# A change to a kernel

A Trainium2 kernel in raw Bass. Each change is traced through the code before it is run; then its result is given, and at the end why.

## The inputs

From the reference program:

~~~python
D_MODEL = 1024
BATCH = 1
SEQ = 512
DEPTH = 2
SWA_Q_HEADS = 8
SWA_KV_HEADS = 2
SWA_HEAD_DIM = 64
WINDOW = 128
ROT_DIM = SWA_HEAD_DIM // 4
ROPE_THETA = 500000.0
GDN_HEADS = 4
GDN_HEAD_DIM = 128
CONV_K = 4
GDN_CHUNK = 64
RET_HEADS = 4
RET_QK_DIM = 256
RET_V_DIM = 512
RET_CHUNK = 128
XPOS_THETA = 10000.0
N_GROUPS = 4
EXPERTS_PER_GROUP = 8
N_EXPERTS = N_GROUPS * EXPERTS_PER_GROUP
TOP_K = 2
D_EXPERT = 512
MOE_BLOCK = 128
EPS = 1e-6
SWA_Q_W = SWA_Q_HEADS * SWA_HEAD_DIM
SWA_KV_W = SWA_KV_HEADS * SWA_HEAD_DIM
GDN_W = GDN_HEADS * GDN_HEAD_DIM
EVEN_SPLITS = (SWA_Q_W, SWA_KV_W, SWA_KV_W, 3 * GDN_W, GDN_W, GDN_HEADS, GDN_HEADS)
EVEN_IN = SWA_Q_W + 2 * SWA_KV_W + 4 * GDN_W + 2 * GDN_HEADS
EVEN_MIX = SWA_Q_W + GDN_W
RET_QK_W = RET_HEADS * RET_QK_DIM
RET_V_W = RET_HEADS * RET_V_DIM
ODD_SPLITS = (RET_QK_W, RET_QK_W, RET_V_W, RET_V_W)
ODD_IN = 2 * RET_QK_W + 2 * RET_V_W
ODD_MIX = RET_V_W
kernel_name = 'hybrid_swa_gdn_retention_hmoe'
def setup_inputs(seed: int = 0) -> dict:
    key = jax.random.key(seed)
    ks = jax.random.split(key, 24)
    f32 = jnp.float32
    n_even = (DEPTH + 1) // 2
    n_odd = DEPTH // 2
    def normal(k, shape, scale):
        return jax.random.normal(k, shape, f32) * scale
    def gain(k, shape):
        return 1.0 + 0.02 * jax.random.normal(k, shape, f32)
    dt = jnp.exp(jax.random.uniform(ks[5], (n_even, GDN_HEADS), f32, np.log(1e-3), np.log(1e-1)))
    return {
        'x': normal(ks[0], (BATCH, SEQ, D_MODEL), 1.0),
        'ln_mix_even': gain(ks[1], (n_even, D_MODEL)),
        'w_in_even': normal(ks[2], (n_even, D_MODEL, EVEN_IN), D_MODEL ** -0.5),
        'conv_w_even': normal(ks[3], (n_even, CONV_K, 3 * GDN_W), CONV_K ** -0.5),
        'a_log_even': jnp.log(jax.random.uniform(ks[4], (n_even, GDN_HEADS), f32, 1.0, 16.0)),
        'dt_bias_even': dt + jnp.log(-jnp.expm1(-dt)),
        'q_gain_even': gain(ks[6], (n_even, SWA_HEAD_DIM)),
        'k_gain_even': gain(ks[7], (n_even, SWA_HEAD_DIM)),
        'sinks_even': normal(ks[8], (n_even, SWA_Q_HEADS), 1.0),
        'gdn_gain_even': gain(ks[9], (n_even, GDN_HEAD_DIM)),
        'w_out_even': normal(ks[10], (n_even, EVEN_MIX, D_MODEL), EVEN_MIX ** -0.5),
        'ln_mix_odd': gain(ks[11], (n_odd, D_MODEL)),
        'w_in_odd': normal(ks[12], (n_odd, D_MODEL, ODD_IN), D_MODEL ** -0.5),
        'w_out_odd': normal(ks[13], (n_odd, ODD_MIX, D_MODEL), ODD_MIX ** -0.5),
        'ln_ffn': gain(ks[14], (DEPTH, D_MODEL)),
        'w_router_group': normal(ks[15], (DEPTH, D_MODEL, N_GROUPS), D_MODEL ** -0.5),
        'b_router_group': normal(ks[16], (DEPTH, N_GROUPS), 0.01),
        'w_router_expert': normal(ks[17], (DEPTH, D_MODEL, N_EXPERTS), D_MODEL ** -0.5),
        'b_router_expert': normal(ks[18], (DEPTH, N_EXPERTS), 0.01),
        'w_gate': normal(ks[19], (DEPTH, N_EXPERTS, D_MODEL, D_EXPERT), D_MODEL ** -0.5),
        'w_up': normal(ks[20], (DEPTH, N_EXPERTS, D_MODEL, D_EXPERT), D_MODEL ** -0.5),
        'w_down': normal(ks[21], (DEPTH, N_EXPERTS, D_EXPERT, D_MODEL), D_EXPERT ** -0.5),
    }
def setup_inputs(seed=0):
    import zlib
    import numpy as np
    out = dict(_drawn_inputs(seed))
    spreads = {}
    factors = {'k_gain_even': 2.751}
    for name, (base, spread) in spreads.items():
        noise = np.random.default_rng([zlib.crc32(name.encode()), seed]).standard_normal(out[name].shape)
        drawn = base * np.exp(spread * noise) if base else spread * noise
        out[name] = jnp.asarray(drawn.astype(out[name].dtype))
    for name, factor in factors.items():
        out[name] = (out[name] * factor).astype(out[name].dtype)
    return out
~~~

## The kernel

This version passes the check below. Parts that the changes do not touch are left out, as marked.

~~~python
from contextlib import ExitStack
import numpy as np
import concourse.bass as bass
from concourse import mybir
F32 = mybir.dt.float32
F32R = mybir.dt.float32r
I32 = mybir.dt.int32
ALU = mybir.AluOpType
ACT = mybir.ActivationFunctionType
AX = mybir.AxisListType.X
P = 128
D = 1024
SEQ = 512
NT = SEQ // P
KT = D // P
# ... lines 16 to 28 left out
def constants():
    i = np.arange(P)
    same = (i[:, None] // CH) == (i[None, :] // CH)
    even = {
        "ident": np.eye(P),
# ... lines 34 to 47 left out
    half = ADH // 8
# ... lines 49 to 70 left out
def program(nc, x, ln_mix_even, w_in_even, conv_w_even, a_log_even, dt_bias_even, q_gain_even, k_gain_even,
# ... lines 72 to 77 left out
    gains = (ln_mix_even, ln_mix_odd)
    ctx = ExitStack()
    with ctx:
        def sb(name, shape, dt=F32):
            return ctx.enter_context(nc.sbuf_tensor(name, shape, dt))
        def sem(name):
            return ctx.enter_context(nc.semaphore(name))
# ... lines 85 to 89 left out
        X = sb("X", [P, NT, D])
        XN, XN_r = sb_twin("XN", [P, NT, D])
        HT, HT_r = sb_twin("HT", [P, KT, SEQ])
        CE = sb("CE", [P, n_even])
        gmix = sb("gmix", [P, 2, KT])
        sumsq = sb("sumsq", [P, NT])
        rstd = sb("rstd", [P, NT])
        mhalf = sb("mhalf", [P, 64])
        WR = sb("WR", [P, KT, NR])
        br = sb("br", [P, NR])
        gcol = sb("gcol", [P, 2, KT])
        SCR_N = 12600
        CO_AT = SCR_N - n_odd
        SCR, SCR_r = sb_twin("SCR", [P, SCR_N])
        PARAMS = 16 * 7
        PB = [ctx.enter_context(nc.psum_tensor(f"bank{i}", [P, 512], F32)) for i in range(8)]
        def const(name):
            a, b = ce[name]
            return CE[:, a:b]
        ident, ones = const("ident"), const("ones")
        HTU = ring_r[:, 1, :].rearrange("p (k n) -> p k n", k=KT)
        HTU0 = ring_r[:, 4, :].rearrange("p (k n) -> p k n", k=KT)
        WU0 = ring_r[:, 5, :]
        WU = [ring_r[:, 5, :], ring_r[:, 0, :]]
        def split_mm(pe, out, lhs, rhs, first, last):
            for i, (a, b) in enumerate(((0, 0), (0, 1), (1, 0))):
                mm = pe.matmul(out, lhs[a], rhs[b], start=(first and i == 0), stop=(last and i == 2))
            return mm
        class Carve:
            def __init__(self, tensor, size):
                self.t, self.n, self.size = tensor, 0, size
            def __call__(self, n):
                a = self.n
                self.n += n
                assert self.n <= self.size, (self.n, self.size)
                return self.t[:, a:a + n]
        chunks = []
        def slot_of(c):
            return ring[:, c % RING, :]
        def k_rows(w, a, b):
            return w[:, a:b].rearrange("(p k) n -> p k n", p=P)
        w_e = w_in_even[0]
        c_kv = len(chunks)
        chunks.append([(lambda s: s[:, 0:KT * 264].rearrange("p (k n) -> p k n", k=KT)[:, :, 0:256], k_rows(w_e, 512, 768)),
                       (lambda s: s[:, 0:KT * 264].rearrange("p (k n) -> p k n", k=KT)[:, :, 256:264], k_rows(w_e, 2816, 2824))])
        c_q = len(chunks)
        chunks.append([(lambda s: s.rearrange("p (k n) -> p k n", k=KT), k_rows(w_e, 0, 512))])
        gdn_at = []
        for h in range(GH):
            if h == 2:
                chunks += [[]] * 4
            gdn_at.append(len(chunks))
            src = w_e[:, 768:2816].rearrange("(p k) (s n) -> p k s n", p=P, s=4)[:, :, :, h * GD:(h + 1) * GD]
            chunks.append([(lambda s, i=i: s.rearrange("p (k s n) -> p k s n", k=KT, s=4)[:, :, i, :], src[:, :, i, :]) for i in range(4)])
        chunks += [[]] * 2
        c_oute = len(chunks)
        for g in range(2):
            chunks.append([(lambda s: s.rearrange("p (k n) -> p k n", k=4),
                            w_out_even[0, g * 512:(g + 1) * 512, :].rearrange("(p k) n -> p k n", p=P))])
        c_moe = [len(chunks)]
        for i in range(NE // 2):
            chunks += [[None]] * 6
        w_o = w_in_odd[0]
        odd_w = {}
        for h in range(RH):
            src = w_o[:, 0:2048].rearrange("(p k) (s n) -> p k s n", p=P, s=2)[:, :, :, h * RQ:(h + 1) * RQ]
            odd_w["qk", h] = [(lambda s, i=i: s.rearrange("p (k s n) -> p k s n", k=KT, s=2)[:, :, i, :], src[:, :, i, :]) for i in range(2)]
            for name, base in (("v", 2048), ("z", 4096)):
                odd_w[name, h] = [(lambda s: s.rearrange("p (k n) -> p k n", k=KT), k_rows(w_o, base + h * RV, base + (h + 1) * RV))]
            odd_w["out", h] = [(lambda s: s.rearrange("p (k n) -> p k n", k=4),
                                w_out_odd[0, h * RV:(h + 1) * RV, :].rearrange("(p k) n -> p k n", p=P))]
        odd_order = [("qk", 0)]
        for h in range(RH):
            odd_order += [("v", h), ("z", h)] + ([("qk", h + 1)] if h < RH - 1 else []) + [("out", h)]
        odd_at = {}
        RAW = RING // 2
        for j, name in enumerate(odd_order):
            if j and j % RAW == 0:
                chunks += [[]] * (RING - RAW)
            odd_at[name] = (j, len(chunks))
            chunks.append(odd_w[name])
        c_moe.append(len(chunks))
        for i in range(NE // 2):
            chunks += [[None]] * 6
# ... lines 174 to 181 stand in the diff
        ss_done, rstd_done, xn_done, tr_done, tr_out_a, tr_out_d = (sem(s) for s in (
            "ss_done", "rstd_done", "xn_done", "tr_done", "tr_out_a", "tr_out_d"))
        act_step, dve_step, pool_step = sem("act_step"), sem("dve_step"), sem("pool_step")
        S = {}
        def sg(name):
            if name not in S:
                S[name] = sem(name)
            return S[name]
        class Steps:
            def __init__(self, eng, s):
                self.eng, self.sem, self.n = eng, s, 0
            def __call__(self, ins):
                ins.then_inc(self.sem, 1)
                self.n += 1
            def wait(self):
                self.eng.wait_ge(self.sem, self.n)
            def then(self, ins):
                self(ins)
                self.wait()
        def alone(eng):
            eng.sem_inc(turns, 1)
        R_EVEN, R_MOE0, R_ODD, R_MOE1 = 8, 12, 12 + 32, 12 + 32 + 4
        TR_OUT = (0, 16, 20, 36, 40)
        NORM_BANKS = {0: ((0, 1, 2, 3), (0, 1, 2, 3)), 2: ((6, 7, 0, 1), (2, 3, 4, 5))}
        def x_wait(eng, ph, t):
            if ph == 0:
                eng.wait_ge(sg(f"x_in{t}"), 16)
            else:
                eng.wait_ge(resid, [0, 2 * (t + 1), R_EVEN + t + 1, R_ODD - 8 + 2 * (t + 1)][ph])
        def norm_act(act, ph):
            for t in range(NT):
                square_act(act, ph, t)
        def square_act(act, ph, t):
            x_wait(act, ph, t)
            act.activation(XN[:, t, :], X[:, t, :], ACT.Square, accum_out=sumsq[:, t:t + 1]).then_inc(ss_done, 1)
        def norm_at(ph, q, k):
            cols = (slice(None), k, slice(2 * q * P, 2 * (q + 1) * P))
            bank = PB[NORM_BANKS[ph][q][k // 2]][:, (k % 2) * 2 * P:(k % 2 + 1) * 2 * P]
# ... lines 220 to 226 stand in the diff
                at, bank, gain = norm_at(ph, q, k)
                act.wait_ge(tr_done, 8 * ph + 4 * q + k // 2 + 1)
                act.activation((HTU if ph else HTU0)[at], bank, ACT.Copy, scale=gain).then_inc(tr_out_a, 1)
        def norm_pool(pool, ph, step, tiles=range(NT)):
            for t in tiles:
                if ph and t == 0:
                    pool.wait_ge(*(moe_wait(0, "routed", 1) if ph == 2 else (xn_done, NT * (ph // 2 + 1))))
# ... lines 234 to 263 stand in the diff
        prm = s_(640 + 8 + 4 + 4 + 128)
        cwr, cw = s_(128), s_(48)
        qk_gain, sink_b, alog_b, dtb_b, gdn_gain = prm[:, 0:640], prm[:, 640:648], prm[:, 648:652], prm[:, 652:656], prm[:, 656:784]
        smalls = s_(400)
        sm_n = [0]
        def small(n):
            a = sm_n[0]
            sm_n[0] += n
            assert sm_n[0] <= 400
            return smalls[:, a:a + n]
        g_raw, g_abs, g_e, g_sp, g_val, beta, ea = (small(16) for _ in range(7))
        G_col, GL_col, kd_scale, eG = (small(16) for _ in range(4))
        mixed = s_.n
        A1 = s_(NT * 776).rearrange("p (t n) -> p t n", t=NT)
        qT = s_(4 * SEQ).rearrange("p (j n) -> p j n", j=4)
        kT = s_(SEQ)
        SC = s_(AH * 256).rearrange("p (h n) -> p h n", h=AH)
        PT = s_(AH * 256).rearrange("p (h n) -> p h n", h=AH)
        rt = s_(4 * 320).rearrange("p (a n) -> p a n", a=4)
        a_ss, a_rs = small(40), small(40)
        a_max, a_nmax, a_sum, a_sink, a_rec = (small(8) for _ in range(5))
        QKv = A1[:, :, 0:640]
        sq_tmp = SCR[:, mixed + NT * 776:mixed + NT * 776 + NT * 640].rearrange("p (t n) -> p t n", t=NT)
        G_STAGES = dict(g_by_dve=("g_pre", "g_one", "g_gates", "g_left"), g_by_act=("g_exp", "g_ln"))
        def g_stage(name):
            by = next(k for k, v in G_STAGES.items() if name in v)
            return sg(by), G_STAGES[by].index(name) + 1
        WUQ = ring_r[:, 3, :]
        E_GDN, E_OUT, E_KVQ = 6, 6 + 4 * GH, 6
        def kvq_part(i):
            if i < 2:
                return c_kv, WU0, slice(i * KT * 132, (i + 1) * KT * 132)
            return c_q, WUQ, slice((i - 2) * SLOT // 4, (i - 1) * SLOT // 4)
        def split_kvq_act(act, i):
            c, up, a = kvq_part(i)
            act.wait_ge(w_landed[c], landed(c))
            act.copy(up[:, a], slot_of(c)[:, a]).then_inc(sg("e_upper"), 1)
        def split_kvq_dve(dve, i):
            c, up, a = kvq_part(i)
            dve.wait_ge(sg("e_upper"), i + 1)
            dve.tensor_tensor(ring_r[:, c, a], slot_of(c)[:, a], up[:, a].bitcast(F32), ALU.subtract).then_inc(sg("kvq_lower"), 1)
        def gdn_part(a, n):
            return a.rearrange("p (k s n) -> p k s n", k=KT, s=4)[:, :, n % 4, :]
        def split_gdn_act(act, n):
            if n >= 4 * GH:
                return
            h, i = n // 4, n % 4
            c = gdn_at[h]
            act.wait_ge(w_landed[c % RING], landed(c))
            if n < 4:
                act.wait_ge(sg("a_proj"), 4)
            else:
                act.wait_ge(*((sg("d_z"), h) if i == 3 else (sg("d_proj"), 3 * (h - 1) + i + 1)))
            act.copy(gdn_part(WU0, n), gdn_part(slot_of(c), n)).then_inc(sg("e_upper"), 1)
        def split_gdn_pool(pool, n):
            c = gdn_at[n // 4]
            pool.wait_ge(sg("e_upper"), E_GDN + n + 1)
            pool.tensor_tensor(gdn_part(ring_r[:, c % RING, :], n), gdn_part(slot_of(c), n), gdn_part(WU0, n).bitcast(F32), ALU.subtract).then_inc(sg("e_lower"), 1)
        def oute_part(i):
            return c_oute + i // 4, slice(i % 4 * SLOT // 4, (i % 4 + 1) * SLOT // 4)
        def split_oute_act(act, i):
            c, a = oute_part(i)
            act.wait_ge(sg("d_z"), GH)
            act.wait_ge(w_landed[c % RING], landed(c))
            act.copy(ring_r[:, 4 + i // 4, a], slot_of(c)[:, a]).then_inc(sg("e_upper"), 1)
        def attn_pe(pe):
            for n in range(8):
                c, t = (c_kv, n) if n < 4 else (c_q, n - 4)
                if n in (0, 2):
                    pe.wait_ge(tr_out_d, KT * (n // 2 + 1))
                if n >= 4:
                    pe.wait_ge(sg("a_proj_out"), n - 3)
                width = 264 if n < 4 else 512
                w = [a[:, 0:KT * width].rearrange("p (k n) -> p k n", k=KT) for a in (WU0 if n < 4 else WUQ, ring_r[:, c, :])]
                for k in range(KT):
                    if n % 4 == 0 and k % 2 == 0:
                        pe.wait_ge(sg("kvq_lower"), 1 + k // 4 if n == 0 else 3 + k // 2)
                    mm = split_mm(pe, PB[4 + n % 4][:, 0:width], [a[:, k, t * P:(t + 1) * P] for a in (HTU0, HT_r)], [a[:, k, :] for a in w], k == 0, k == KT - 1)
                mm.then_inc(sg("a_proj"), 1)
# ... lines 343 to 349 stand in the diff
            pe.wait_ge(sg("a_proj_out"), 8)
            for n in range(5):
                gproj_pe(pe, n)
            pe.wait_ge(sg("a_rope"), 1)
            pe.wait_ge(sg("d_conv_ready"), 1)
            for t in range(NT):
                b = PB[2 + t % 2]
                if t >= 2:
                    pe.wait_ge(sg("a_qt_out"), t - 1)
                for j in range(4):
                    pe.transpose(b[:, j * P:(j + 1) * P], QKv[:, t, j * P:(j + 1) * P], ident)
                pe.transpose(PB[6][:, t * P:(t + 1) * P], QKv[:, t, 512:640], ident).then_inc(sg("a_qt"), 1)
            for t in range(NT):
                if t == 0:
                    pe.wait_ge(sg("a_qt_out"), NT + 1)
                    pe.wait_ge(*g_stage("g_left"))
                lo = max(t - 1, 0) * P
                n = (t + 1) * P - lo
                if t:
                    pe.wait_ge(sg("a_masked"), 4 * t)
                for g in range(2):
                    for j in range(4):
                        h = 4 * g + j
                        mm = pe.matmul(PB[h // 2][:, (h % 2) * 256 + 256 - n:(h % 2) * 256 + 256], qT[64 * g:64 * g + 64, j, t * P:(t + 1) * P],
                                       kT[64 * g:64 * g + 64, lo:lo + n], start=True, stop=True)
                        if h % 2:
                            mm.then_inc(sg("a_scores"), 1)
                gproj_pe(pe, 5 + 3 * t)
                gproj_pe(pe, 6 + 3 * t)
                pe.wait_ge(sg("a_exp"), AH * (t + 1))
                for hp in range(4):
                    if hp == 1 or t + hp == 0:
                        g_left_bank(pe, 6 + 3 * t if hp else 2)
                    if hp >= 2:
                        pe.wait_ge(sg("a_pt_out"), 4 * t + hp - 1)
                    for h in (2 * hp, 2 * hp + 1):
                        for b in range(0 if t else 1, 2):
                            mm = pe.transpose(PB[4 + hp % 2][:, (h % 2) * 256 + b * P:(h % 2) * 256 + (b + 1) * P], SC[:, h, b * P:(b + 1) * P], ident)
                    mm.then_inc(sg("a_pt"), 1)
                for h in range(AH):
                    pe.wait_ge(sg("a_pt_out"), 4 * t + h // 2 + 1)
                    if t and h == 0:
                        pe.wait_ge(sg("a_y"), t)
                    for b in range(0 if t else 1, 2):
                        mm = pe.matmul(PB[6][:, h * 64:(h + 1) * 64], PT[:, h, b * P:(b + 1) * P],
                                       A1[:, t - 1 + b, 640 + 64 * (h // 4):704 + 64 * (h // 4)], start=(b == (0 if t else 1)), stop=(b == 1))
                mm.then_inc(sg("a_pv"), 1)
                gproj_pe(pe, 7 + 3 * t)
        def attn_act(act, step):
            for n in range(8):
                t = n % 4
                act.wait_ge(sg("a_proj"), n + 1)
                if n < 4:
                    act.copy(A1[:, t, 512:776], PB[4 + n % 4][:, 0:264]).then_inc(sg("a_proj_out"), 1)
                else:
                    act.copy(A1[:, t, 0:512].rearrange("p (j g d) -> p g j d", j=4, g=2),
                             PB[4 + n % 4][:, :].rearrange("p (g j d) -> p g j d", g=2, j=4)).then_inc(sg("a_proj_out"), 1)
                if n == 3:
                    for i in range(4):
                        split_gdn_act(act, i)
                    act.wait_ge(params_in, PARAMS)
                    act.wait_ge(*g_stage("g_pre"))
                    act.activation(g_e, g_abs, ACT.Exp, scale=-1.0)
                    act.activation(ea[:, 0:4], alog_b, ACT.Exp)
                    act.activation(beta.rearrange("p (t h) -> p t h", t=NT), A1[:, :, 772:776], ACT.Exp, scale=-1.0).then_inc(sg("g_by_act"), 1)
                    act.wait_ge(*g_stage("g_one"))
                    act.activation(g_sp, g_e, ACT.Ln).then_inc(sg("g_by_act"), 1)
            act.wait_ge(sg("a_proj_out"), 8)
            act.activation(sq_tmp, QKv, ACT.Square).then_inc(sg("a_sq"), 1)
            for n in range(5):
                gproj_act(act, n)
            for t in range(NT):
                act.wait_ge(sg("a_qt"), t + 1)
                act.copy(qT[:, :, t * P:(t + 1) * P], PB[2 + t % 2][:, :].rearrange("p (j q) -> p j q", j=4)).then_inc(sg("a_qt_out"), 1)
            act.copy(kT, PB[6][:, :]).then_inc(sg("a_qt_out"), 1)
            split_gdn_act(act, 8)
            for n in range(3):
                gsilu_act(act, n)
            for t in range(NT):
                act.wait_ge(sg("a_max"), t + 1)
# ... lines 430 to 447 left out
        def attn_dve(dve, step):
            dve.wait_ge(params_in, PARAMS)
            dve.wait_ge(consts_in, 16)
# ... lines 451 to 501 left out
            for t in range(NT):
# ... lines 503 to 521 left out
                dve.tensor_tensor(XN[:, t, 0:512].rearrange("p (h d) -> p h d", h=AH), PB[6][:, :].rearrange("p (h d) -> p h d", h=AH),
# ... lines 523 to 527 left out
        zs_at = lambda h: XN[:, :, 512 + h * GD:512 + (h + 1) * GD]
        def g_bank(n):
            return PB[(7, 5, 4, 7, 5)[n] if n < 5 else (7, 5, 7)[(n - 5) % 3]]
        def g_left_bank(eng, n):
            eng.wait_ge(*((sg("d_zs"), n // 4 + 1) if n % 4 == 3 else (sg("d_x"), 3 * (n // 4) + n % 4 + 1)))
# ... lines 533 to 607 left out
        def set_free(eng):
            eng.wait_ge(sg("a_y"), NT)
            eng.wait_ge(sg("d_z"), GH)
        def sq(bank, r, t, n=0):
            return bank[r, (n * NT + t) * HB:(n * NT + t + 1) * HB]
        def gdn_pe(pe):
# ... lines 614 to 628 left out
            def kv(h):
# ... lines 630 to 638 left out
                for s, b in zip((1, 2), kv_banks(h)):
                    for t in range(NT):
                        mm = pe.transpose(b[:, t * P:(t + 1) * P], cv[:, s, t * P:(t + 1) * P], ident)
# ... lines 642 to 699 left out
            def z_transposed(h):
                pe.wait_ge(sg("d_v_out"), nth(h, NT - 1, NT))
                pe.wait_ge(sg("d_zs"), h + 1)
                for t in range(NT):
                    mm = pe.transpose(heads[h].A[:, t * P:(t + 1) * P], zs_at(h)[:, t, :], ident)
# ... lines 705 to 990 left out
        def oute_pe(pe):
            pe.wait_ge(sg("d_y"), GH)
            for n in range(8):
# ... lines 994 to 996 left out
                for j in range(4):
                    mm = pe.transpose(PB[n % 4][:, j * P:(j + 1) * P], XN[:, t, g * 512 + j:(g + 1) * 512:4], ident)
# ... lines 999 to 1019 left out
        def oute_dve(dve):
# ... lines 1021 to 1026 left out
            for n in range(8):
                t, half = n // 2, n % 2
                dve.wait_ge(sg("m_out"), n + 1)
                xs = X[:, t, half * 512:(half + 1) * 512]
# ... lines 1031 to 1038 left out
        XG, XTt = s_(D), s_(D).rearrange("p (k n) -> p k n", k=KT)
        SIL, HHT = s_(512), s_(512)
        YU, YL = r32(s_(D)), r32(s_(D))
# ... lines 1042 to 1067 left out
        def over_done(l, name):
            return next(sg(f"m{l}_over_{eng}") for eng, stages in OVER.items() if name in stages)
# ... lines 1070 to 1081 left out
        def route_pool(pool, l):
# ... lines 1083 to 1085 left out
            pool.dma_start(WR[:, :, 0:NG], k_rows(w_router_group[l], 0, NG)).then_inc(router_in, 16)
            pool.dma_start(WR[:, :, NG:NR], k_rows(w_router_expert[l], 0, NE)).then_inc(router_in, 16)
            pool.dma_start(br[:, 0:NG], b_router_group[l:l + 1, :].to_broadcast([P, NG])).then_inc(router_in, 16)
            pool.dma_start(br[:, NG:NR], b_router_expert[l:l + 1, :].to_broadcast([P, NE])).then_inc(router_in, 16)
# ... lines 1090 to 1092 left out
        def raw_pe(pe, l, t):
# ... lines 1094 to 1100 left out
            for kk in range(2):
                for j in range(4):
                    mm = pe.transpose(raw_bank(t, kk)[:, j * P:(j + 1) * P], X[:, t, 4 * kk + j:D:KT], ident)
# ... lines 1104 to 1129 left out
        def raw_out(eng, copy, l, t, kk):
            ph = 2 * l + 1
            eng.wait_ge(tr_done, 8 * ph + 2 * t + kk + 1)
            if t >= 2:
                eng.wait_ge(*moe_wait(l, f"logits{t - 2}", 1))
# ... lines 1135 to 1139 left out
        def router_act(act, l):
            ph = 2 * l + 1
            act.wait_ge(*((sg("r_tr"), NT * RH) if l else (sg("m_tr"), 8)))
            def upper(t):
                act.wait_ge(rstd_done, NT * ph + t + 1)
                act.activation(by_parity(XNU[:, t, :]), by_pairs(X[:, t, :]), ACT.Copy, scale=rstd[:, t:t + 1]).then_inc(moe_sem(l, "xn_upper"), 1)
# ... lines 1146 to 1152 left out
        def router_gain(dve, l):
            dve.wait_ge(router_in, 64 * (l + 1))
            dve.wait_ge(gcol_in, 16)
            dve.tensor_tensor(WR[:, :, :], WR[:, :, :], gcol[:, l, :, None].to_broadcast([P, KT, NR]), ALU.mult).then_inc(moe_sem(l, "gain"), 1)
        def lower_dve(dve, l, t):
            dve.wait_ge(*moe_wait(l, "xn_upper", t + 1))
            dve.scalar_tensor_tensor(by_parity(XN_r[:, t, :]), by_pairs(X[:, t, :]), rstd[:, t:t + 1], by_parity(XNU[:, t, :].bitcast(F32)),
# ... lines 1160 to 1188 left out
        def route_dve(dve, l, step):
# ... lines 1190 to 1194 left out
            step.then(dve.tensor_tensor(LG, tg(R_BANK[:, 0:NT * NR]), bt(rstd[:, :], NR), ALU.mult))
# ... lines 1196 to 1250 left out
        def xt_mm(pe, g):
            for j in range(4):
                mm = pe.transpose(BX[g][:, j * P:(j + 1) * P], XG[:, g * 512 + j:(g + 1) * 512:4], ident)
# ... lines 1254 to 1257 left out
        def ot_mm(pe):
            for t in range(NT):
                mm = pe.transpose(BOT[:, t * P:(t + 1) * P], OHG[:, t, :], ident)
# ... lines 1261 to 1272 left out
        def ht_mm(pe):
            for j in range(4):
                mm = pe.transpose(BH[:, j * P:(j + 1) * P], SIL[:, j:512:4], ident)
# ... lines 1276 to 1294 left out
        def x_part(m):
            return X[:, m // 2, (m % 2) * 512:(m % 2) * 512 + 512]
# ... lines 1297 to 1302 left out
        def pairs_loop(eng, pair):
            pair(0, 0)
            pair(1, 1)
            with eng.Fori(1, PAIRS // 2 - 1) as q:
# ... lines 1307 to 1589 left out
        def experts_sp(sp, l):
            mats = (w_gate[l], w_up[l], w_down[l])
            def load(i, q):
                c = c_moe[l] + q
                sp.wait_ge(*(released[c - RING] if is_at(i, 0) else freed(l, q, i)))
                src = mats[q // 2].rearrange("e (p k) n -> p e (k n)", p=P)[:, one(2 * i + q % 2), :]
                sp.dma_start(slot_of(c), src.rearrange("p e n -> p (e n)"), max_dma_last_dim=4096).then_inc(w_landed[c % RING], 16)
            for q in range(6):
                load(0, q)
            with sp.Fori(1, PAIRS) as i:
                for q in range(6):
                    load(i, q)
        def overflow_sp(sp, l):
            ms = lambda n: moe_sem(l, n)
            mw = lambda n, v: moe_wait(l, n, v)
            sp.wait_ge(*mw("routed", 1))
            n_most = sp.value_load(cnt[0:1, 0:1], min_val=0, max_val=SEQ)
            with sp.If(n_most > SLOTS):
                sp.wait_ge(*mw("y", NE))
                with sp.Fori(1, SEQ // SLOTS) as b:
                    with sp.Fori(0, PAIRS) as i:
                        n = (b - 1) * PAIRS + i
                        for q, name in enumerate(("v_g0", "v_g1", "v_u0", "v_u1", "v_y0", "v_y1")):
                            src = (w_gate[l], w_up[l], w_down[l])[q // 2].rearrange("e (p k) n -> p e (k n)", p=P)[:, bass.ds(2 * i + q % 2, 1), :]
                            sp.dma_start(w_over(l), src.rearrange("p e n -> p (e n)"), max_dma_last_dim=4096).then_inc(ms("v_w"), 16)
                            sp.wait_ge(*over_wait(l, name, n))
                        alone(sp)
# ... lines 1617 to 1630 left out
        VO = XN[:, 0:2, :].rearrange("p a (b n) -> p (a b) n", b=2)
        ZS = XN[:, 2:4, :].rearrange("p a (b n) -> p (a b) n", b=2)
# ... lines 1633 to 1645 left out
        def split_lower(eng, j, qs=range(4)):
            c = odd_at[odd_order[j]][1]
            for q in qs:
                at = slice(q * SLOT // 4, (q + 1) * SLOT // 4)
                eng.wait_ge(sg("r_upper"), 4 * j + q + 1)
                eng.tensor_tensor(ring_r[:, c % RING, at], slot_of(c)[:, at], WU[j % 2][:, at].bitcast(F32), ALU.subtract).then_inc(sg("r_lower"), 1)
# ... lines 1652 to 1730 left out
        def ret_yt_pe(pe, h, t):
# ... lines 1732 to 1736 left out
            for j in range(4):
                mm = pe.transpose(PB[6 + t % 2][:, j * P:(j + 1) * P], OY[:, t, j:512:4], ident)
# ... lines 1739 to 1756 left out
        def ret_act(act, step):
            act.wait_ge(odd_in, 16)
# ... lines 1759 to 1789 left out
                split_lower(pool, at("z", h))
                split_lower(pool, at("qk", h + 1) if h < RH - 1 else at("out", h))
                pool.wait_ge(sg("r_o_out"), NT * (h + 1))
                step.then(pool.tensor_scalar(r_rs, r_ss, 1.0 / RV, EPS, ALU.mult, ALU.add))
                pool.tensor_tensor(r_rs, r_rs, mhalf[:, 0:NT], ALU.pow).then_inc(sg("r_rstd"), 1)
                if h < RH - 1:
                    split_lower(pool, at("out", h))
                    split_lower(pool, at("v", h + 1))
        def ret_dve(dve, step):
            dve.wait_ge(odd_in, 16)
            cs, sn = const_odd_("xcos"), const_odd_("xsin")
            def rotate(h, which):
                for s, R in which:
                    dve.wait_ge(sg("r_qk"), 2 * h + s + 1)
                    e_, o_ = PB[2 * s][:, :], PB[2 * s + 1][:, :]
                    step(dve.tensor_tensor(rtmp[0], e_, cs, ALU.mult))
                    step(dve.tensor_tensor(rtmp[1], o_, sn, ALU.mult))
                    step(dve.tensor_tensor(rtmp[2], o_, cs, ALU.mult))
                    step(dve.tensor_tensor(rtmp[3], e_, sn, ALU.mult))
                    step.wait()
                    step(dve.tensor_tensor(R[:, 0, :], rtmp[0], rtmp[1], ALU.subtract))
                    dve.tensor_tensor(R[:, 1, :], rtmp[2], rtmp[3], ALU.add).then_inc(sg("r_rot"), 1)
                    step.wait()
                    dve.wait_ge(sg("r_rot"), 2 * h + s + 1)
            def yt_lower(h, t):
                dve.wait_ge(sg("r_yt"), NT * h + t + 1)
                dve.tensor_tensor(YTl[:, t], PB[6 + t % 2][:, :].rearrange("p (j q) -> p j q", j=4), YTr[:, t].bitcast(F32), ALU.subtract).then_inc(sg("r_ytl"), 1)
            both = ((0, QR), (1, KR))
            rotate(0, both)
            for h in range(RH):
                for kt in range(NT):
                    dve.wait_ge(sg("r_in"), NT * h + (kt + 1 if kt < 2 else NT))
                    dve.tensor_tensor(ATr[kt], AT_BANK[kt], const_odd_(f"decay{h}")[:, 0:(NT - kt) * P], ALU.mult).then_inc(sg("r_at"), 1)
                dve.wait_ge(sg("r_rstd"), h + 1)
                for t in range(NT):
                    dve.wait_ge(sg("r_zs"), NT * h + t + 1)
                    dve.scalar_tensor_tensor(OY[:, t, :], OY[:, t, :], r_rs[:, t:t + 1], ZS[:, t, :], ALU.mult, ALU.mult).then_inc(sg("r_y"), 1)
                    if h == RH - 1 and t == 2:
                        yt_lower(h, 0)
                if h < RH - 1:
                    rotate(h + 1, both[0:1])
                for t in range(NT) if h < RH - 1 else range(1, NT):
                    yt_lower(h, t)
                if h < RH - 1:
                    rotate(h + 1, both[1:2])
                for n in range(8):
                    t, half = n // 2, n % 2
                    dve.wait_ge(sg("r_out"), 8 * h + n + 1)
                    xs = X[:, t, half * 512:(half + 1) * 512]
                    dve.wait_ge(resid, R_MOE0 + 8 * h)
                    dve.tensor_tensor(xs, xs, PB[4 + n % 2][:, :], ALU.add).then_inc(resid, 1)
                    if h == RH - 1:
                        if n == 1:
                            router_gain(dve, 1)
                        router_dve(dve, 1, n)
        released = {c_kv: (sg("a_proj"), 4), c_q: (sg("a_proj"), 8)}
        for h in range(GH):
            released[gdn_at[h]] = (sg("d_z"), h + 1)
        for h in (2, 3):
            released[gdn_at[h]] = (sg("d_y"), GH)
        for c in range(c_oute - 2, c_oute):
            released[c] = (sg("m_out"), 8)
        for g in range(2):
            released[c_oute + g] = (sg("m_out"), 8)
        for l in range(2):
            for i in range(PAIRS):
                for q in range(6):
                    released[c_moe[l] + 6 * i + q] = freed(l, q, i + 1)
        for j, name in enumerate(odd_order):
            released[odd_at[name][1]] = left[j]
        for c in range(c_moe[0] + 6 * PAIRS, c_moe[1]):
            if c not in released:
                released[c] = left[-1] if c % RING != 1 else left[odd_at["z", RH - 1][0]]
        stored = sem("stored")
        R_END = (0, R_EVEN, R_MOE0, R_ODD, R_MOE1)[upto]
        block = ctx.enter_context(nc.Block())
        @block.sync
        def _(sp):
            tokens = x[0].rearrange("(t p) d -> p t d", p=P)
            sp.dma_start(X[:, 0, :], tokens[:, 0, :]).then_inc(sg("x_in0"), 16)
# ... lines 1870 to 1875 stand in the diff
                    sp.wait_ge(sg("d_qd"), GH)
                elif c == gdn_at[1]:
                    sp.wait_ge(sg("a_proj"), 8)
                elif c >= RING:
                    sp.wait_ge(*released[c - RING])
                for dst, src in chunks[c]:
                    sp.dma_start(dst(slot_of(c)), src).then_inc(w_landed[c % RING], 16)
            for c in range(c_moe[0]):
                if chunks[c]:
# ... lines 1885 to 1890 stand in the diff
                for c in odd_chunks[0:RAW] if upto > 2 else ():
                    load(c)
                overflow_sp(sp, 0)
            if upto > 2:
                for c in odd_chunks[RAW:]:
                    load(c)
            if upto > 3:
                experts_sp(sp, 1)
                overflow_sp(sp, 1)
            for t in range(NT):
                sp.wait_ge(resid, R_END - NT + t + 1 if upto == 4 else R_END)
                sp.dma_start(out[0].rearrange("(t p) d -> p t d", p=P)[:, t, :], X[:, t, :]).then_inc(stored, 16)
            sp.wait_ge(stored, 16 * NT)
        @block.gpsimd
# ... lines 1905 to 1911 stand in the diff
                             (qk_gain[:, 512:640].rearrange("p (h d) -> p h d", h=AKV), k_gain_even[0:1, None, :].to_broadcast([P, AKV, ADH])),
                             (sink_b, sinks_even[0:1, :].to_broadcast([P, AH])),
                             (alog_b, a_log_even[0:1, :].to_broadcast([P, GH])),
                             (dtb_b, dt_bias_even[0:1, :].to_broadcast([P, GH])),
                             (gdn_gain, gdn_gain_even[0:1, :].to_broadcast([P, GD]))):
                pool.dma_start(dst, src).then_inc(params_in, 16)
            pool.dma_start(cwr[0:48, :], conv_w_even[0].rearrange("i (c n) -> (i c) n", n=P)).then_inc(params_in, 16)
            if upto > 1:
                route_pool(pool, 0)
            if upto > 1:
                pool.dma_start(gcol[:, :, :], ln_ffn.rearrange("l (p k) -> p l k", p=P)).then_inc(gcol_in, 16)
            for n in range(4):
                split_gdn_pool(pool, n)
            attn_pool(pool, step)
            for n in range(4, 4 * GH):
                split_gdn_pool(pool, n)
            gdn_pool(pool, step)
            if upto > 1:
                norm_pool(pool, 1, step)
                pool.wait_ge(*moe_wait(0, "logits3", 1))
                pool.dma_start(SCR[:, CO_AT:SCR_N], const_odd).then_inc(odd_in, 16)
            if upto > 2:
                if upto > 3:
                    route_pool(pool, 1)
                norm_pool(pool, 2, step)
                split_lower(pool, 1)
                ret_pool(pool, step)
            if upto > 3:
                norm_pool(pool, 3, step)
        @block.scalar
        def _(act):
            step = Steps(act, act_step)
            norm_act(act, 0)
            norm_act_out(act, 0, 0)
            for i in range(2):
                split_kvq_act(act, i)
            norm_act_out(act, 0, 1)
            for i in range(2, 6):
                split_kvq_act(act, i)
            attn_act(act, step)
            gdn_act(act, step)
            oute_act(act)
            for l in range(2):
                if upto > 2 * l + 1:
                    router_act(act, l)
                    route_act(act, l)
                    experts_act(act, l, step)
                if l == 0 and upto > 2:
                    norm_act(act, 2)
                    for q in range(2):
                        norm_act_out(act, 2, q)
                    split_act(act, 1)
                    ret_act(act, step)
        @block.vector
        def _(dve):
            step = Steps(dve, dve_step)
            for t in range(3):
                norm_dve(dve, 0, t)
            norm_dve_out(dve, 0, 0, range(2))
            norm_dve(dve, 0, 3)
            norm_dve_out(dve, 0, 0, range(2, KT))
            for i in range(2):
                split_kvq_dve(dve, i)
            norm_dve_out(dve, 0, 1, range(KT))
            for i in range(2, 6):
                split_kvq_dve(dve, i)
            attn_dve(dve, step)
            gdn_dve(dve, step)
            oute_dve(dve)
            for l in range(2):
                if upto > 2 * l + 1:
                    route_dve(dve, l, step)
                    experts_dve(dve, l, step)
                if l == 0 and upto > 2:
                    norm_dve(dve, 2, 2)
                    norm_dve_out(dve, 2, 0, range(2))
                    norm_dve(dve, 2, 3)
                    norm_dve_out(dve, 2, 0, range(2, KT))
                    norm_dve_out(dve, 2, 1, range(KT))
                    ret_dve(dve, step)
# ... lines 1992 to 2009 left out
def kernel(**inputs):
# ... lines 2011 to 2019 left out
    args.append(nc.dram_tensor("out_0_dram", (1, SEQ, D), F32, kind="ExternalOutput").ap())
# ... lines 2021 to 2023 left out
~~~

## The check

Each version is built for the chip and then run in the instruction-level simulator with its race detector on. The run must end, and the outputs must be finite and agree with the reference within bounds. A version can fail by a data race, a semaphore race, a deadlock, NaN or inf, wrong values, a read of memory that it has not written, or a refusal by the build. The simulator fills memory that was never written with NaN and refuses most reads of bytes that still belong to an earlier tile.

## Change 1, to the kernel above

~~~diff
--- before.py
+++ after.py
@@ -174,8 +174,9 @@
         def landed(c):
             return 16 * sum(len(chunks[d]) for d in range(c % RING, c + 1, RING))
         w_landed = [sem(f"w_landed{s}") for s in range(RING)]
-        ident_in, consts_in, params_in, odd_in, gain_in, router_in, gcol_in = (sem(s) for s in (
-            "ident_in", "consts_in", "params_in", "odd_in", "gain_in", "router_in", "gcol_in"))
+        ident_in, consts_in, params_in, odd_in, router_in, gcol_in = (sem(s) for s in (
+            "ident_in", "consts_in", "params_in", "odd_in", "router_in", "gcol_in"))
+        gain_in = [sem(f"gain_in{i}") for i in range(2)]
         mhalf_set = sem("mhalf_set")
         turns = sem("turns")
         resid = sem("resid")
@@ -220,7 +221,7 @@
             return cols, bank, gmix[:, ph // 2, k:k + 1]
         def norm_act_out(act, ph, q):
             if q == 0:
-                act.wait_ge(gain_in, 32)
+                act.wait_ge(gain_in[ph // 2], 16)
                 if ph:
                     act.wait_ge(*moe_wait(0, "y", NE))
             for k in range(KT):
@@ -234,30 +235,28 @@
                 pool.wait_ge(ss_done, NT * ph + t + 1)
                 step.then(pool.tensor_scalar(rstd[:, t:t + 1], sumsq[:, t:t + 1], 1.0 / D, EPS, ALU.mult, ALU.add))
                 pool.tensor_tensor(rstd[:, t:t + 1], rstd[:, t:t + 1], mhalf[:, 0:1], ALU.pow).then_inc(rstd_done, 1)
-        def gain_pool(pool):
-            for i in range(2):
-                pool.dma_start(gmix[:, i, :], gains[i][0].rearrange("(p k) -> p k", p=P)).then_inc(gain_in, 16)
-        def rstd_diag(t):
-            return XN[:, t, 0:P]
+        def gain_load(eng, i):
+            eng.dma_start(gmix[:, i, :], gains[i][0].rearrange("(p k) -> p k", p=P)).then_inc(gain_in[i], 16)
         def norm_dve(dve, ph, t):
-            if ph == 0 and t == 0:
-                dve.wait_ge(ident_in, 16)
-                dve.wait_ge(gain_in, 32)
             dve.wait_ge(rstd_done, NT * ph + t + 1)
-            dve.tensor_scalar(rstd_diag(t), ident, rstd[:, t:t + 1], None, ALU.mult).then_inc(xn_done, 1)
+            dve.tensor_scalar(XN[:, t, :], X[:, t, :], rstd[:, t:t + 1], None, ALU.mult).then_inc(xn_done, 1)
         def norm_dve_out(dve, ph, q, ks):
             for k in ks:
                 at, bank, gain = norm_at(ph, q, k)
+                if q + k == 0:
+                    dve.wait_ge(gain_in[ph // 2], 16)
                 dve.wait_ge(tr_out_a, TR_OUT[ph] + KT * q + k - k % 2 + 2)
                 dve.scalar_tensor_tensor(HT_r[at], bank, gain, (HTU if ph else HTU0)[at].bitcast(F32), ALU.mult, ALU.subtract).then_inc(tr_out_d, 1)
         def norm_pe(pe, ph):
             for t in range(NT):
                 q, half = t // 2, t % 2
+                if ph + t == 0:
+                    pe.wait_ge(ident_in, 16)
                 pe.wait_ge(xn_done, NT * (ph // 2) + t + 1)
                 for k in range(KT):
                     if ph == 0 and t == 2 and k % 2 == 0:
                         pe.wait_ge(tr_out_d, k + 2)
-                    mm = pe.matmul(norm_at(ph, q, k)[1][:, half * P:(half + 1) * P], X[:, t, k:D:KT], rstd_diag(t), start=True, stop=True)
+                    mm = pe.transpose(norm_at(ph, q, k)[1][:, half * P:(half + 1) * P], XN[:, t, k:D:KT], ident)
                     if half and k % 2:
                         mm.then_inc(tr_done, 1)
         s_ = Carve(SCR, SCR_N)
@@ -343,7 +342,6 @@
             pe.wait_ge(*g_stage("g_gates"))
             pe.wait_ge(params_in, PARAMS)
             pe.wait_ge(consts_in, 16)
-            pe.wait_ge(ident_in, 16)
             pe.transpose(PB[2][:, 0:48], cwr[0:48, :], ident[0:48, 0:48]).then_inc(sg("d_cw"), 1)
             pe.matmul(PB[0][:, 0:16], const("cum"), g_val, start=True, stop=True)
             pe.matmul(PB[1][:, 0:16], const("chunk"), g_val, start=True, stop=True).then_inc(sg("g_cum"), 1)
@@ -1870,6 +1868,7 @@
             sp.dma_start(ident, const_even[:, 0:P]).then_inc(ident_in, 16)
             for t in range(1, NT):
                 sp.dma_start(X[:, t, :], tokens[:, t, :]).then_inc(sg(f"x_in{t}"), 16)
+            gain_load(sp, 0)
             def load(c):
                 if c in (c_oute, c_oute + 1):
                     sp.wait_ge(sg("d_kk"), GH)
@@ -1885,6 +1884,7 @@
                     load(c)
                 if c == c_q:
                     sp.dma_start(CE[:, P:], const_even[:, P:]).then_inc(consts_in, 16)
+                    gain_load(sp, 1)
             odd_chunks = [odd_at[name][1] for name in odd_order]
             if upto > 1:
                 experts_sp(sp, 0)
@@ -1905,7 +1905,6 @@
         def _(pool):
             step = Steps(pool, pool_step)
             pool.memset(mhalf[:, :], -0.5).then_inc(mhalf_set, 1)
-            gain_pool(pool)
             pool.wait_ge(mhalf_set, 1)
             norm_pool(pool, 0, step)
             for dst, src in ((qk_gain[:, 0:512].rearrange("p (h d) -> p h d", h=AH), q_gain_even[0:1, None, :].to_broadcast([P, AH, ADH])),
~~~

### Trace

1. The diff, hunk by hunk.
   - Semaphores: the single `gain_in` becomes a list of two.
   - `norm_act_out`: at `q == 0` the wait is now `gain_in[ph // 2], 16`, formerly `gain_in, 32`.
   - `gain_pool` becomes `gain_load(eng, i)`, and `rstd_diag` goes. `norm_dve` drops its ident and gain waits and writes all of `XN[:, t, :]` from `X`, where it wrote a diagonal into `XN[:, t, 0:P]`. `norm_dve_out` gains a wait at `q + k == 0`. `norm_pe` waits `ident_in` once and transposes `XN[:, t, k:D:KT]`, where it multiplied `X` by the diagonal.
   - `attn_pe`: its `ident_in` wait goes.
   - SP: `gain_load(sp, 0)` after the X loads, and `gain_load(sp, 1)` after the `CE[:, P:]` load.
   - Pool: the call `gain_pool(pool)` goes.

2. Arithmetic. Before, out[m, n] = sum over p of X[p, t, 8m+k] times diag(rstd)[p, n], which is X[n, t, 8m+k] * rstd[n]. Now XN[n, t, 8m+k] = X * rstd, and the transpose puts it at [m, n]. For k = 0 this takes columns 0, 8, ..., 1016. For k = 7 it takes 7, ..., 1023, so 128 columns either way and a [128, 128] operand. The gain is still applied in the evacuations, `scale=gain` on ACT and `bank, gain` on DVE, with gmix laid out "(p k)", so partition m and column k hold index 8m+k. The result is the same up to rounding.

3. Legality. `XN` is the fp32 side of the twin, `ident` is `CE[:, 0:P]` in fp32 SBUF, and the output is an fp32 bank. The Trainium skill's PSUM page lets a transpose write its input dtype, here 4 bytes. The output slice is 128 columns of a 512-column bank. Does a later transpose into the same bank damage its neighbour? Four tiles (two k, two halves) share a bank. By that page `first_mm` clears only bits, not data, and nothing accumulates. The DVE `tensor_scalar` has one tensor input plus a [P,1] scalar, all starting at partition 0, so no operand pair straddles quadrants.

4. Who wrote XN before DVE overwrites all of it? `square_act` writes `XN[:, t, :]` and increments `ss_done`. Pool waits `ss_done, NT * ph + t + 1`, then increments `rstd_done`, and DVE waits `rstd_done, NT * ph + t + 1`. For ph 0, t 0 the values are 1 and 1. For ph 2, t 0 they are 9 and 9, and for t 3 they are 12 and 12. The WAW between Square and the DVE write is therefore ordered. Square already covered all 1024 columns of the tile, so a reader of columns 128..1023 from an earlier phase would already have had to be finished before Square. The enlarged DVE write adds no new window against those readers.

5. Is X complete when DVE reads it? In ph 0 ACT waits `x_in{t}` at 16 before Square, and the chain of step 4 carries that to DVE. In ph 2 ACT waits `resid` at `R_EVEN + t + 1`, which is 9 for t 0 and 12 for t 3, the same guard that covers Square's read of X. The chain then passes through Pool back to DVE, so a same-engine read after write of X also has a semaphore path.

6. Does PE read XN only after DVE has written it? `pe.wait_ge(xn_done, NT * (ph // 2) + t + 1)` gives 1..4 in ph 0 and 5..8 in ph 2. The increment sits on the XN-writing instruction itself. DVE produces tiles in order: three, then tile 3 after two outputs. Calls for ph 2 tiles 0 and 1 are in left-out lines, but their number and place are untouched by the diff.

7. Is XN overwritten while PE still reads it? In ph 0 the attention result goes to `XN[:, t, 0:512]` and the gates to `XN[..., 512:]`, both taken from banks that PE fills after `norm_pe`. `attn_pe` first waits `tr_out_d, KT`, and `tr_out_d, 2*KT` at n = 2. Those come from ACT and DVE after `tr_done`, so the transposes are complete. The TensorE page also states that matmuls complete in program order, and a transpose is such a matmul. In ph 2, `VO` and `ZS` alias all of XN. Their data come from projections that need HT, hence the evacuated transposes. The PE call list is left out, but the projections for v and z stand behind q and k, whose [.., SEQ] product takes all 512 tokens. The old code already kept its diagonal in `XN[:, t, 0:P]`, inside VO and ZS for each tile. The `tr_out_d` dependence closes the wider read.

8. The later WAR on X: PE no longer reads X in these phases, DVE does. The next X writers are `oute_dve` and `ret_dve`, on the same engine and behind `m_out` and `r_out`. These come from PE work that follows `xn_done`. Closed.

9. ident. SP increments `ident_in` once, by 16, and PE waits 16 at `ph + t == 0`, ahead of its first transpose. This wait stands on PE for good, so dropping the later one in `attn_pe` loses nothing, because `attn_pe` needs HT from `norm_pe`. DVE no longer waits itself. Any later DVE or Pool use of `ident` would follow `tr_out_a` or `e_upper`, which follow `tr_done`, which follows PE's wait. The order carries over.

10. gain. `gmix[:, 0, :]` has one DMA with its own semaphore. ACT waits 16 in `norm_act_out(act, 0, 0)`, and DVE waits at q 0, k 0, which `range(2)` includes. For ph 2 both wait `gain_in[1]`, and `norm_dve_out(dve, 2, 0, range(2))` again includes k 0. Calls with q 1 or k from 2 follow on the same engine. Each semaphore sees one increment of 16, so no wait can be met by another DMA. The split actually matters, since the DMA page warns against two transfers in flight sharing one count. Both loads move 8 fp32 per partition over 128 partitions, legal on SP's queue with no cast.

11. Deadlock. Before `gain_load(sp, 0)` SP issues only loads with no wait. `gain_load(sp, 1)` follows chunks 0 and 1. `c_q` is 1, the branches for `c_oute` and `gdn_at[1]` do not apply, and `c >= RING` is false since the ring has at least six slots by `ring_r[:, 5, :]`. It runs once. PE at ph 0, t 2, k 0 waits `tr_out_d` 2. DVE gives this after k 0 and 1 of q 0, which need tiles 0 and 1 transposed, `tr_done` 1, `gain_in[0]` and `tr_out_a` 2 from ACT. PE at k 2 waits 4. DVE first does `norm_dve(dve, 0, 3)`, which needs only Pool. No cycle.

12. PSUM sharing. ACT reads a bank after `tr_done` and DVE after `tr_out_a` at `k - k % 2 + 2`, when ACT has finished both columns of the bank. PE rewrites after `tr_out_d` at k + 2. The transposes keep the same banks and the same increment at `half and k % 2`, four per q. Unchanged counts: 4, 8 in ph 0.

13. Pool. `mhalf_set` is still waited before `norm_pool`. `norm_pool` for ph 1 waits `xn_done` 4 and for ph 3 waits 8, still the last DVE read of `rstd`. The scale is still read by the instruction that increments `xn_done`, so rstd is safe to overwrite. One extra semaphore is added; the total cannot be formed from the printed lines, and the growth is one.

14. Weighing. No printed line fails. The riskiest new access is PE's read of the full `XN[:, t, :]`, closed before it by `xn_done` and after it by the `tr_done`, `tr_out_d` chain ahead of any writer of VO, ZS or the attention output. The remaining doubt is a left-out use of `rstd_diag` or of `gain_in` as a single semaphore, or a left-out reader. The forecast is a pass.

Verdict before the run: it passes the check (chance of passing: 93 in 100).

### Result

The version passed the check. It also gave the right result on a Trainium2 chip.

## Why change 1 passed

A near version failed with a semaphore race:

~~~text
SemaphoreRace: Activation (I-681) waits for semaphore $110 gain_in >= 16, which can be met by SP (I-61) (incremented it to 16) and also by SP (I-66) (incremented it to 32): on hardware the wait may pass after either.
~~~

From that version to this one:

~~~diff
--- before.py
+++ after.py
@@ -175,6 +175,7 @@
             return 16 * sum(len(chunks[d]) for d in range(c % RING, c + 1, RING))
         w_landed = [sem(f"w_landed{s}") for s in range(RING)]
-        ident_in, consts_in, params_in, odd_in, gain_in, router_in, gcol_in = (sem(s) for s in (
-            "ident_in", "consts_in", "params_in", "odd_in", "gain_in", "router_in", "gcol_in"))
+        ident_in, consts_in, params_in, odd_in, router_in, gcol_in = (sem(s) for s in (
+            "ident_in", "consts_in", "params_in", "odd_in", "router_in", "gcol_in"))
+        gain_in = [sem(f"gain_in{i}") for i in range(2)]
         mhalf_set = sem("mhalf_set")
         turns = sem("turns")
@@ -221,5 +222,5 @@
         def norm_act_out(act, ph, q):
             if q == 0:
-                act.wait_ge(gain_in, 16 * (ph // 2 + 1))
+                act.wait_ge(gain_in[ph // 2], 16)
                 if ph:
                     act.wait_ge(*moe_wait(0, "y", NE))
@@ -236,5 +237,5 @@
                 pool.tensor_tensor(rstd[:, t:t + 1], rstd[:, t:t + 1], mhalf[:, 0:1], ALU.pow).then_inc(rstd_done, 1)
         def gain_load(eng, i):
-            eng.dma_start(gmix[:, i, :], gains[i][0].rearrange("(p k) -> p k", p=P)).then_inc(gain_in, 16)
+            eng.dma_start(gmix[:, i, :], gains[i][0].rearrange("(p k) -> p k", p=P)).then_inc(gain_in[i], 16)
         def norm_dve(dve, ph, t):
             dve.wait_ge(rstd_done, NT * ph + t + 1)
@@ -244,5 +245,5 @@
                 at, bank, gain = norm_at(ph, q, k)
                 if q + k == 0:
-                    dve.wait_ge(gain_in, 16 * (ph // 2 + 1))
+                    dve.wait_ge(gain_in[ph // 2], 16)
                 dve.wait_ge(tr_out_a, TR_OUT[ph] + KT * q + k - k % 2 + 2)
                 dve.scalar_tensor_tensor(HT_r[at], bank, gain, (HTU if ph else HTU0)[at].bitcast(F32), ALU.mult, ALU.subtract).then_inc(tr_out_d, 1)
~~~

The place most easily broken is the gain load, now two SP DMAs issued at different times: `gain_load(sp, 0)` after the X tiles and `gain_load(sp, 1)` after the `c_q` chunk. Readers of `gmix[:, 0, :]` want only the first. With one semaphore their wait would be `gain_in >= 16`, and the near version's message says that this can be met by SP (I-61), which brings it to 16, and also by SP (I-66), which brings it to 32. Nothing makes SP wait for the first DMA before issuing the second, and the Trainium skill's DMA page says that two DMAs in flight sharing one semaphore can fill each other's count. The wait could then pass before gain 0 has fully landed.

Here `then_inc(gain_in[i], 16)` and `wait_ge(gain_in[ph // 2], 16)` give each load its own count on ACT and DVE. The kernel before the change also shared one semaphore, but waited for 32, the total of both loads, which only both can reach.

The rule comes from the message and that DMA page. The other new access, PE's transpose of all of `XN[:, t, :]`, is held by `wait_ge(xn_done, NT * (ph // 2) + t + 1)`, whose increment sits on the instruction that writes XN.

The trace in hindsight. The forecast was right, and step 10 decided it: one increment of 16 per semaphore, "so no wait can be met by another DMA". Step 7 is the weak one: "The PE call list is left out", so its order of later XN writers was partly inferred. Step 13's claim about phases 1 and 3 rested on `NT * (ph // 2 + 1)`, which does give 4 and 8.

The pass settles the doubt about left-out uses of `rstd_diag` or of `gain_in` as a single semaphore, and the semaphore total.

To carry over. When DMAs that shared a semaphore are moved apart and their readers wait for each one alone, check that no wait below the total can be met by another DMA still in flight; one semaphore per load closes it.
